# A change to a kernel

A Trainium2 kernel in Tile. Each change is traced through the code before it is run; then its result is given, and at the end why.

## The inputs

From the reference program:

~~~python
D_MODEL = 1024
BATCH = 1
SEQ = 512
DEPTH = 1
DEC_BATCH = 8
DEC_SEQ = 8
PAST_LEN = 4096
PAGE_SIZE = 128
D_MIX = D_MODEL
LRU_WIDTH = D_MIX // 2
LRU_HEADS = 8
LRU_HEAD_DIM = LRU_WIDTH // LRU_HEADS
LRU_C = 8.0
CONV_W = 4
POOL_WIDTH = D_MIX - LRU_WIDTH
POOL_WINDOWS = (2, 4, 8, 16)
POOL_GROUPS = len(POOL_WINDOWS)
POOL_GROUP_DIM = POOL_WIDTH // POOL_GROUPS
POOL_MAX = max(POOL_WINDOWS)
D_FF = 2816
MEM_LEN = 256
XA_HEADS = 4
XA_HEAD_DIM = D_MODEL // XA_HEADS
EPS = 1e-6
kernel_name = "hymba_rglru_pool_macaron_memxattn_step"
~~~

The reference program's inputs, by name, type and shape:

~~~text
x_prompt: float32 [1, 512, 1024]
x_sample: float32 [8, 8, 1024]
mem_prompt: float32 [1, 256, 1024]
state_conv: float32 [1, 8, 3, 512]
state_lru: float32 [1, 8, 512]
state_pool: float32 [1, 8, 15, 512]
cache_mem_k: float32 [1, 8, 256, 4, 256]
cache_mem_v: float32 [1, 8, 256, 4, 256]
ffn1_norm: float32 [1, 1024]
ffn1_w_gate: float32 [1, 1024, 2816]
ffn1_w_up: float32 [1, 1024, 2816]
ffn1_w_down: float32 [1, 2816, 1024]
mix_norm: float32 [1, 1024]
w_in: float32 [1, 1024, 1536]
conv_w: float32 [1, 4, 512]
conv_b: float32 [1, 512]
lru_wa: float32 [1, 8, 64, 64]
lru_ba: float32 [1, 512]
lru_wx: float32 [1, 8, 64, 64]
lru_bx: float32 [1, 512]
lru_lambda: float32 [1, 512]
pool_w: float32 [1, 4, 128, 128]
pool_scale: float32 [1, 512]
w_out: float32 [1, 1024, 1024]
xattn_norm: float32 [1, 1024]
mem_norm: float32 [1, 1024]
xattn_wq: float32 [1, 1024, 1024]
xattn_wk: float32 [1, 1024, 1024]
xattn_wv: float32 [1, 1024, 1024]
xattn_wo: float32 [1, 1024, 1024]
ffn2_norm: float32 [1, 1024]
ffn2_w_gate: float32 [1, 1024, 2816]
ffn2_w_up: float32 [1, 1024, 2816]
ffn2_w_down: float32 [1, 2816, 1024]
final_norm: float32 [1024]
~~~

## The kernel

This version passes the check below. Parts that the changes do not touch are left out, as marked.

~~~python
from collections import deque
from contextlib import ExitStack
import concourse.bass as bass
import concourse.tile as tile
from concourse import mybir
from concourse.masks import make_identity
from concourse._compat import with_exitstack
F32 = mybir.dt.float32
F32R = mybir.dt.float32r
AF = mybir.ActivationFunctionType
ALU = mybir.AluOpType
AX = mybir.AxisListType
PSUM = bass.MemoryType.PSUM
P = 128
DC = 8
TP, TS = 512, 64
T = TP + TS
HT = T // 2
# ... lines 19 to 21 left out
PLAIN = (16, 2), (18, 4)
NQ = DC // 2
TAIL = ((0, 320), (320, T))
WARM = 6
WRB, WSB = 6, 4
KP = DC // 2
N11, N12, N21, N22, T1, T2, T3 = range(7)
T4 = N12
LC = 4
NB, ST = 8, 8
CW = 4
CS = TP + CW - 1
CE = CS + NB * (ST + CW - 1)
CN = CE - (CW - 1)
LB, PB = 12, 4
PW = 15
PS = TP + PW
PE_ = PS + NB * (ST + PW)
WINS = (2, 4, 8, 16)
# ... lines 41 to 46 stand in the diff
    ("g1", 8), ("gm", 8), ("gx", 8), ("g2", 8), ("gf", 8), ("gk", 8),
    ("cw", 16), ("cb", 4), ("ba", 4), ("bx", 4), ("lam", 4), ("ps", 4), ("ic", 15),
):
    _C[_name] = _n
    _n += _w
NCONST = _n
NSTATE = LC * NB * 3 + LC * NB + LC * NB * PW
O_PC, O_SC = 0, 12
O_PL, O_SL = 108, 112
O_PP, O_SP = 144, 204
NSMALL = 684
@with_exitstack
def hybrid_step(ctx, tc, a):
    nc = tc.nc
    v, s, te = nc.vector, nc.scalar, nc.tensor
    const = ctx.enter_context(tc.tile_pool(name="const", bufs=1))
    wp = ctx.enter_context(tc.tile_pool(name="wp", bufs=WSB))
    rows = ctx.enter_context(tc.tile_pool(name="rows", bufs=2))
    now, ends = {}, {}
    def begin(name, **kw):
        cm = tc.tile_pool(name=name, reuse_waits="tile", **{"bufs": 1, **kw})
        now[name] = cm.__enter__()
        ends[name] = cm
        return now[name]
    def end(*names):
        for name in names:
            ends.pop(name).__exit__(None, None, None)
            now.pop(name)
    def f(ap):
        return ap.bitcast(F32)
    def halves(ap):
        return ap.rearrange("p (h n) -> p h n", h=2)
    def bank(name):
        return now["ps"].tile([P, 2, 512], F32, tag="ps", bufs=4, name=name)
    cst = const.tile([P, NCONST], F32, name="cst")
    nc.scalar.dma_start(cst, a["consts"])
    def col(name, i=0):
        c = _C[name] + i
        return cst[:, c:c + 1]
    x = const.tile([P, DC, T], F32, name="x")
    pair_ = const.tile([P, 2], F32, name="ones")
    ones, eps = pair_[:, 0:1], pair_[:, 1:2]
    v.memset(ones, 1.0 / (DC * P))
    v.memset(eps, EPS)
    ident = const.tile([P, P], F32, name="ident")
    make_identity(nc, ident)
# ... lines 93 to 102 stand in the diff
    def after_(i, j):
        tc.add_manual_dep(i.ins, j.ins.name, mybir.DependencyInfo(
            mybir.DependencyClass.NoSync, mybir.DependencyReason.DATA), reason="order")
    def mm(*args, **kw):
        i = te.matmul(*args, **kw)
        latest[0] = i.ins
        if "ff" in now:
            if chain[0] is not None:
                tc.add_manual_dep(i.ins, chain[0].name, mybir.DependencyInfo(
                    mybir.DependencyClass.NoSync, mybir.DependencyReason.DATA), reason="order")
            chain[0] = i.ins
        return i
    warm = now["ff"].tile([P, 512], F32, tag="u", bufs=2, name="warm")
    for _ in range(WARM):
# ... lines 117 to 124 left out
    def background(n=1):
        for _ in range(min(n, len(jobs) + len(added))):
# ... lines 127 to 138 left out
    def split(hi, lo, src, scale=None):
        if scale is None:
            i = cast[0] = s.copy(hi, src)
            if first[0] is not None:
                after_(i, first[0])
            return v.tensor_tensor(out=lo, in0=src, in1=f(hi), op=ALU.subtract)
        s.activation(hi, src, AF.Copy, scale=scale)
        return v.scalar_tensor_tensor(out=lo, in0=src, scalar=scale, in1=f(hi), op0=ALU.mult, op1=ALU.subtract)
    def panel(dram, n, m, name, behind=None, load_behind=None):
        raw = wp.tile([P, n, m], F32, tag="wr", bufs=WRB, name=f"wr_{name}")
        i = nc.sync.dma_start(raw, dram)
        if load_behind is not None:
            after_(i, load_behind)
        hi = wp.tile([P, n, m], F32R, tag="wh", name=f"wh_{name}")
        lo = wp.tile([P, n, m], F32R, tag="wl", name=f"wl_{name}")
        i = split(hi, lo, raw)
        if behind is not None:
            after_(i, behind)
        return hi, lo
    def mm3(out, w, xx, first, last):
        (wh, wl), (xh, xl) = w, xx
        steps = ((wh, xh), (wh, xl), (wl, xh))
        for i, (lhs, rhs) in enumerate(steps):
            for o, r in zip(out, rhs):
                mm(o, lhsT=lhs, rhs=r, start=first and i == 0, stop=last and i == 2)
    def outs(ps, n=HT):
        return [ps[:, h, :n] for h in range(2)]
    def project(ps, w, xx, order=range(DC), hs=(0, 1), first=True, last=True):
        order = list(order)
        for i, k in enumerate(order):
            mm3([ps[:, h, :HT] for h in hs], (w[0][:, k, :], w[1][:, k, :]),
                [[t[:, k, h * HT:(h + 1) * HT] for h in hs] for t in xx],
                first and i == 0, last and i == len(order) - 1)
    def operand(name, pool):
        return [pool.tile([P, DC, T], F32R, tag="A", bufs=2, name=f"{name}{i}") for i in "hl"]
    class Norm:
        def __init__(self, gain, name, pool):
            self.gain, self.name = gain, name
            self.xx = operand(name, pool)
            self.acc = rows.tile([P, T], F32, tag="acc", bufs=1, name=f"acc_{name}")
        def split(self, j):
            split(self.xx[0][:, j, :], self.xx[1][:, j, :], x[:, j, :], col(self.gain, j))
        def add(self, j):
            self.split(j)
            square_sum(self.acc, j)
        def start(self, ps):
            self.q = row_factor([self.acc], self.name, ps[:, 1, :])
        def rstd(self):
            return spread(self.q, self.name)
        def rstd_wide(self):
            return row_factor_wide(self.acc, self.name)
    def square_sum(acc, j, c0=0, c1=T):
        if j == 0:
            s.activation(acc[:, c0:c1], x[:, j, c0:c1], AF.Square)
        else:
            sq = rows.tile([P, T], F32, tag="sq", name="sq")[:, :c1 - c0]
            s.activation(sq, x[:, j, c0:c1], AF.Square)
            v.tensor_add(acc[:, c0:c1], acc[:, c0:c1], sq)
# ... lines 197 to 199 left out
    def row_factor(accs, name, ps, n=T, parts=2):
# ... lines 201 to 203 left out
        u, y, q = (rows.tile([P, 8], F32, tag=f"rf{i}", bufs=1, name=f"rf{i}_{name}")[:, :k] for i in range(3))
        for i, o in enumerate(offs):
            for j, part in enumerate(accs):
# ... lines 207 to 211 left out
    def rsqrt(q, u, y):
        v.reciprocal(q, y)
        v.scalar_tensor_tensor(out=y, in0=u, scalar=-0.5, in1=q, op0=ALU.mult, op1=ALU.mult)
        v.tensor_mul(y, y, q)
        return v.scalar_tensor_tensor(out=q, in0=y, scalar=1.5, in1=q, op0=ALU.add, op1=ALU.mult)
    def row_factor_wide(acc, name, n=T):
        h = n // 2
        ps = bank(f"mw_{name}")
        r = rows.tile([P, n], F32, tag=f"rstd{n}", bufs=1, name=f"rstd_{name}")
        parts_ = [rows.tile([P, T], F32R, tag="sq", name=f"acc{q}_{name}")[:, :n] for q in "hl"]
        split(*parts_, acc)
        for i in range(2):
            for k, q in enumerate(parts_):
                te.matmul(ps[:, i, :h], lhsT=mean, rhs=q[:, i * h:(i + 1) * h], start=k == 0, stop=k == 1)
        u, y = (rows.tile([P, T], F32, tag="sq", name=f"{q}_{name}")[:, :n] for q in ("var", "t"))
        v.tensor_scalar(halves(u), ps[:, :, :h], EPS, None, op0=ALU.add)
# ... lines 228 to 231 left out
        v.tensor_scalar(y, y, -0.5, 1.5, op0=ALU.mult, op1=ALU.add)
        v.tensor_mul(r, r, y)
        return r
    def spread(q, name, n=T):
        h = n // 2
        pr = bank(f"rs_{name}")
        for i, o in enumerate(blocks(n)):
            te.matmul(pr[:, o // h, o % h:o % h + P], lhsT=q[:, i:i + 1].to_broadcast([P, P]), rhs=ident,
                      start=True, stop=True)
        r = rows.tile([P, n], F32, tag=f"rstd{n}", bufs=1, name=f"rstd_{name}")
# ... lines 242 to 250 stand in the diff
            return self.xx[q][p // 2][:, p % 2, b, :]
        def split(self, j):
            b = N11 + 2 * (j % 2)
            hi, lo = (q[j // 4][:, j // 2 % 2, b:b + 2, :] for q in self.xx)
            split(hi, lo, halves(x[:, j, :]), ncol(self.gain, j))
        def sums(self, p, t):
            hi, lo = (q[p // 2][:, p % 2] for q in self.xx)
            c1, c2 = 2 * p, 2 * p + 1
            x11, x12 = (x[:, c1, h * HT:(h + 1) * HT] for h in range(2))
            x22 = x[:, c2, HT:]
            b = halves(rows.tile([P, T], F32, tag="sq", name=f"b_{self.name}{p}"))
            b12, b22 = b[:, 0, :], b[:, 1, :]
            t1, t2, t3 = (t[:, i, :] for i in range(3))
            s.activation(b12, x12, AF.Copy, scale=col(self.gain, c1))
            s.activation(b22, x22, AF.Copy, scale=col(self.gain, c2))
            v.scalar_tensor_tensor(out=t1, in0=x11, scalar=ncol(self.gain, c1), in1=b12, op0=ALU.mult, op1=ALU.add)
            v.tensor_sub(t2, b22, t1)
            v.tensor_sub(t3, b12, b22)
            split(hi[:, T1:T3 + 1, :], lo[:, T1:T3 + 1, :], t)
        def last(self, i, t):
            self.last_sum(i, t)
            self.last_split(i, t)
        def last_split(self, i, t):
            hi, lo = (q[i] for q in self.xx)
            split(hi[:, :, T4, :], lo[:, :, T4, :], t)
        def last_sum(self, i, t):
            hi, lo = (q[i] for q in self.xx)
            for k in range(2):
                c2 = 4 * i + 2 * k + 1
                v.scalar_tensor_tensor(out=t[:, k, :], in0=x[:, c2, :HT], scalar=col(self.gain, c2),
                                       in1=f(hi[:, k, T2, :]), op0=ALU.mult, op1=ALU.subtract)
            v.tensor_sub(t, t, f(lo[:, :, T2, :]))
    def product(out, w, n, b, start):
        for k in range(KP):
            for i, (qw, qx) in enumerate(((0, 0), (0, 1), (1, 0))):
                mm(out, lhsT=w(qw, k), rhs=n.part(qx, k, b), start=start and k == 0 and i == 0,
                   stop=k == KP - 1 and i == 2, skip_group_check=True)
    def ffn(name, n, fp, turn, plain, head=False):
        wstd, wgu, wq, wd = (a[f"{name}_{q}"] for q in ("s", "gu", "d", "dp"))
        def single(tag, nm_):
            return now["ff"].tile([P, 512], F32, tag=tag, bufs={"u": 2, "d": 4}.get(tag, 1), name=nm_)
        def small_tile(nm_):
            return fp.tile([P, HT], F32, tag="pc", bufs=2, name=nm_)
        def full_tile(nm_):
            return fp.tile([P, T], F32, tag="e", bufs=3, name=nm_)
        def raw_tile(nm_):
            return wp.tile([P, 2, KP, P], F32, tag="wr", bufs=WRB, name=nm_)
        def std(ps, w, ks):
            for k in ks:
                mm3(ps, (w[0][:, k, :], w[1][:, k, :]),
                    [[n.part(q, k // 2, N11 + 2 * (k % 2) + h) for h in range(2)] for q in range(2)],
# ... lines 302 to 306 left out
        def pieces(ps, sb):
            return [(q[:, :HT], sb[:, h * HT:(h + 1) * HT]) for h, q in enumerate(ps)]
        def cols(ps):
            return [q[:, :HT] for q in ps]
        def std_out(i, pg, pu):
            e = full_tile("e")
            for (p, q), (_, rr) in zip(pieces(pg, e), pieces(pg, r)):
# ... lines 314 to 316 left out
            for p, q in pieces(pu, e):
                v.scalar_tensor_tensor(out=q, in0=p, scalar=-1.0, in1=q, op0=ALU.mult, op1=ALU.mult)
            raw[i] = e
        raws, W = {}, {}
        out_ = [None]
        def parts_of(src, nm_):
            w = [wp.tile([P, 2, KP, P], F32R, tag=tag, name=f"{tag}_{nm_}") for tag in ("wh", "wl")]
            split(*w, src)
            if out_[0] is not None and nm_ == "e":
                after_(cast[0], out_[0])
            return [lambda q, k, i=i: w[q][:, i, k, :] for i in range(2)]
        def load_11(f, behind=None):
            if f < FFC:
                raws[f] = [raw_tile("r0")]
                i = nc.sync.dma_start(raws[f][0], wgu[f - plain, :, 0:2])
                if behind is not None:
                    after_(i, behind)
        def load_12(f, behind=None):
            if f < FFC:
                raws[f].append(raw_tile("r1"))
                i = nc.sync.dma_start(raws[f][1][:, 0], wgu[f - plain, :, 2])
                if behind is not None:
                    after_(i, behind)
        def sum_eh(f):
            if f < FFC:
                r0, r1 = raws[f]
                i = v.tensor_add(r1[:, 1], r0[:, 0], r0[:, 1])
                if head and f == plain:
                    after_(i, row_done)
                nc.gpsimd.dma_start(r0[:, 0], wgu[f - plain, :, 3], accum_op=ALU.add)
        def load_22(f):
            if f < FFC:
                raw22[f] = wp.tile([P, KP, P], F32, tag="wr", bufs=WRB, name="r22")
                nc.sync.dma_start(raw22[f], wgu[f - plain, :, 3])
        def prepare_e(f):
            if f < FFC:
                W[f] = {}
                W[f]["E"], W[f]["11"] = parts_of(raws[f][0], "e")
        def prepare_g(f):
            if f < FFC:
                r0, r1 = raws[f]
                v.tensor_add(r0[:, 1], r0[:, 1], r0[:, 0])
                v.tensor_add(r0[:, 0], r0[:, 1], r1[:, 0])
                W[f]["G"], W[f]["F"] = parts_of(r0, "g")
        def prepare_h(f):
            if f < FFC:
                W[f]["12"], W[f]["H"] = parts_of(raws.pop(f)[1], "h")
        def prepare_22(f):
            w = [wp.tile([P, KP, P], F32R, tag=tag, name=f"{tag}_22") for tag in ("wh", "wl")]
            split(*w, raw22.pop(f))
            W[f]["22"] = lambda q, k: w[q][:, k, :]
        steps = deque()
        panels = [(gi, j) for gi in range(len(PLAIN)) for j in range(DC)]
        fetched, wdown = {}, {}
        def fetch(i):
            if i < len(panels) and i not in fetched:
                gi, j = panels[i]
                c0, fg = PLAIN[gi]
                c0 -= PLAIN[0][0]
                fetched[i] = wp.tile([P, fg, P], F32, tag="wr", bufs=WRB, name=f"wr_d{j}")
                nc.sync.dma_start(fetched[i], wd[j, :, c0:c0 + fg, :])
        def make(i, pool=None):
            if i < len(panels) and i not in wdown:
# ... lines 380 to 384 left out
                    w = [pool.tile([P, PLAIN[gi][1], P], F32R, name=f"t{q}{j}") for q in "hl"]
                split(*w, fetched[i])
                wdown[i] = w
        def down(gi, after=None):
# ... lines 389 to 404 left out
                    add = rows.tile([P, T], F32, tag="sq", name="add")
# ... lines 406 to 484 left out
        def quick(g):
# ... lines 486 to 494 left out
            def s11(i):
                ensure(4 * i + 2)
                ps[i] = cols([single("d", q) for q in ("dU", "dC", "dA", "dD")])
                U, C, A, D = ps[i]
                put(i, "11", N11, U, True)
                s.copy(A, U)
            def sE(i):
                U, C, A, D = ps[i]
                put(i, "E", T1, C, True)
                t = halves(rows.tile([P, T], F32, tag="acc", bufs=1, name="add_e"))
# ... lines 505 to 508 left out
            def sF(i):
                ensure(4 * i + 3)
                U, C, A, D = ps[i]
                put(i, "F", T2, U, False)
                s.copy(D, U)
            def s12(i):
                U, C, A, D = ps[i]
                put(i, "12", N21, A, False)
                ps[i, 1] = rows.tile([P, T], F32, tag="sq", name="add_1")
                take(ps[i, 1][:, :HT], A, -1)
            def sH(i):
                ensure(4 * i + 4)
                U, C, A, D = ps[i]
                put(i, "H", T3, U, False)
                ps[i, 2] = rows.tile([P, T], F32, tag="sq", name="add_2")
                take(ps[i, 2][:, HT:], U, 1)
            def sG(i):
                ensure(4 * i + 5)
                U, C, A, D = ps[i]
# ... lines 528 to 531 left out
            def s22(i):
                U, C, A, D = ps[i]
# ... lines 534 to 571 left out
            ms = rows.tile([P, T], F32, tag="acc", bufs=1, name=f"ms_{n.name}")[:, :5]
# ... lines 573 to 595 left out
        for i, c0, m, o in moves:
# ... lines 597 to 631 left out
        before = None
        def fill():
            go(1)
        def finish_chunk(c):
            w, U, g = c
# ... lines 637 to 648 left out
        for f in range(plain, FFC):
            w = W[f]
            U, C, A = (single(tag, f"p{tag}")[:, :HT] for tag in "uca")
# ... lines 652 to 722 left out
        after = turn()
# ... lines 724 to 734 left out
        i = s.activation(rows.tile([P, T], F32, tag="acc", bufs=1, name="table")[:, :1], ones, AF.Sqrt)
        after_(i, cast[0])
        ws = [wdown[gi * DC + j] for j in range(DC)]
        acc = rows.tile([P, T], F32, tag="acc", bufs=1, name="acc_f")
# ... lines 739 to 748 left out
        for c0, c1 in TAIL:
            late = []
            for j in range(DC):
# ... lines 752 to 767 left out
                else:
                    sq = rows.tile([P, T], F32, tag="sq", name="sq")[:, :c1 - c0]
# ... lines 770 to 808 left out
    if True:
# ... lines 810 to 818 left out
        for c0, c1 in ((0, 2 * LC), (2 * LC, 3 * LC)):
            gw = wp.tile([P, c1 - c0, P], F32, tag="wr", bufs=WRB, name="gw")
# ... lines 821 to 825 left out
        c8, e1, t1, z, z2 = (tiny(q) for q in ("c8", "e1", "t1", "z", "z2"))
# ... lines 827 to 829 left out
        v.tensor_scalar(t1, t1, 0.0, None, op0=ALU.max)
# ... lines 831 to 868 left out
        def lru_in(c):
            u = mp.tile([P, CE], F32, tag="u", bufs=2, name=f"u{c}")
            g_.memset(u[:, 0:CW - 1], 0.0)
            g_.tensor_copy(seqs(u, CS, ST + CW - 1, 0, CW - 1), st_conv[:, c])
            evict(u, CW - 1, ST + CW - 1, CW - 1, ps["l", c])
            g_.tensor_copy(small_view(O_PC, c, 3), u[:, TP:TP + 3])
            g_.tensor_copy(small_view(O_SC, c, NB, 3), seqs(u, CS, ST + CW - 1, ST, 3))
            us[c] = u
        def lru_conv(c):
            u = us[c]
            uc = ltemp(f"uc{c}")
            s.activation(uc, u[:, 0:CN], AF.Identity, scale=col("cw", c), bias=col("cb", c))
            for k in range(1, CW):
                v.scalar_tensor_tensor(out=uc, in0=u[:, k:k + CN], scalar=col("cw", k * LC + c), in1=uc,
                                       op0=ALU.mult, op1=ALU.add)
            uch, ucl = ltemp(f"uch{c}", F32R), ltemp(f"ucl{c}", F32R)
            split(uch, ucl, uc)
            ucs[c] = uc, uch, ucl
        CH = CN // 2
        def lru_gates(c):
            uc, *ux = ucs[c]
            ri[c] = []
            for k, bias in ((0, "ba"), (LC, "bx")):
                pg = bank(f"pg{c}_{k}")
                mm3(outs(pg, CH), (gwh[:, k + c, :], gwl[:, k + c, :]),
                    [[q[:, h * CH:(h + 1) * CH] for h in range(2)] for q in ux], True, True)
                g = ltemp(f"ri{k}_{c}")
                s.activation(halves(g), pg[:, :, :CH], AF.Sigmoid, bias=col(bias, c))
                ri[c].append(g)
            v.tensor_mul(ri[c][1], ri[c][1], uc)
        def lru_scan(cs):
            for c in cs:
# ... lines 901 to 905 left out
                s.activation(m, aa, AF.Square)
                v.scalar_tensor_tensor(out=rg, in0=m, scalar=1.0, in1=rg, op0=ALU.add, op1=ALU.mult)
                v.tensor_scalar(rg, rg, -1.0, 0.0, op0=ALU.mult, op1=ALU.max)
                v.memset(seqs(aa, TP, ST + CW - 1, CW - 2, 1), 0.0)
                aas[c] = aa
            for c in cs:
# ... lines 912 to 914 left out
                v.tensor_copy(seqs(m, TP, ST + CW - 1, CW - 2, 1), st_lru[:, c, :].unsqueeze(2))
                v.tensor_tensor_scan(h, aas[c], m, 0.0, op0=ALU.mult, op1=ALU.add)
                g_.tensor_copy(small_view(O_PL, c, 1), h[:, TP - 1:TP])
                g_.tensor_copy(small_view(O_SL, c, NB, 1), seqs(h, TP, ST + CW - 1, ST + CW - 2, 1))
                hs[c] = h
        def pool_in(c):
            e = ptemp(PE_, f"pe{c}")
            g_.memset(e[:, 0:PW], 0.0)
            g_.tensor_copy(seqs(e, PS, ST + PW, 0, PW), st_pool[:, c])
            evict(e, PW, ST + PW, PW, ps["p", c])
            g_.tensor_copy(small_view(O_PP, c, PW), e[:, TP:TP + PW])
            g_.tensor_copy(small_view(O_SP, c, NB, PW), seqs(e, PS, ST + PW, ST, PW))
            es[c] = e
        def pool_delta(c):
            e, win = es[c], WINS[c]
            cur, n = e, 1
            while n < win:
                q = ptemp(PE_, f"pq{c}_{n}")
# ... lines 933 to 936 left out
            d = rows.tile([P, T], F32, tag="sq", name=f"pd{c}")
            v.scalar_tensor_tensor(out=d[:, :TP], in0=cur[:, PW:PS], scalar=1.0 / win, in1=e[:, PW:PS],
                                   op0=ALU.mult, op1=ALU.subtract)
            v.scalar_tensor_tensor(out=d[:, TP:].rearrange("p (b k) -> p b k", k=ST),
                                   in0=seqs(cur, PS, ST + PW, PW, ST), scalar=1.0 / win,
                                   in1=seqs(e, PS, ST + PW, PW, ST), op0=ALU.mult, op1=ALU.subtract)
            t = mp.tile([P, PW], F32, tag="pt", name=f"pt{c}")
            v.tensor_mul(t[:, :win - 1], cur[:, PW:PW + win - 1], cst[:, _C["ic"]:_C["ic"] + win - 1])
            v.tensor_sub(d[:, :win - 1], t[:, :win - 1], e[:, PW:PW + win - 1])
            split(*es[c], d)
        def pool_out(c):
            po = bank(f"po{c}")
            mm3(outs(po), (gwh[:, 2 * LC + c, :], gwl[:, 2 * LC + c, :]),
                [[q[:, h * HT:(h + 1) * HT] for h in range(2)] for q in es[c]], True, True)
            split(halves(yy[0][:, LC + c, :]), halves(yy[1][:, LC + c, :]), po[:, :, :HT], col("ps", c))
        def gate_in(c):
            gs[c] = ltemp(f"g{c}")[:, :T]
            return v.tensor_mul(halves(gs[c]), ps["g", c][:, :, :HT], halves(r))
        def gate_out(c):
            g = gs[c]
            v.tensor_mul(g[:, :TP], g[:, :TP], hs[c][:, :TP])
            q = g[:, TP:].rearrange("p (b k) -> p b k", k=ST)
            v.tensor_mul(q, q, seqs(hs[c], TP, ST + CW - 1, CW - 1, ST))
            split(yy[0][:, c, :], yy[1][:, c, :], g)
# ... lines 961 to 963 left out
        r = nm.rstd()
# ... lines 965 to 987 left out
        lru_gates(3)
        lru_scan((2, 3))
        pool_out(3)
        proj("g", 3)
        gate_in(3)
        for c in range(LC):
            i = s.activation(gs[c], gs[c], AF.Gelu_apprx_tanh)
            if c > 1:
                after_(i, roots[-1])
        for c in range(LC):
# ... lines 998 to 1018 stand in the diff
            project(*wos[j], yy, range(LC, DC), last=False)
            if j < 2:
                continue
            for i in range(3) if j == 2 else (j,):
# ... lines 1023 to 1028 stand in the diff
            if j == 5:
# ... lines 1030 to 1054 stand in the diff
            for k in range(DC):
# ... lines 1056 to 1083 stand in the diff
        c0 = 8 * ML
        pst = at[:, c0:c0 + 2 * ML].rearrange("p (g n) -> p g n", n=ML)
        pss = at[:, c0 + 2 * ML:c0 + 4 * ML].rearrange("p (g m n) -> p g m n", g=2, m=2)
        so = [at[:, c0 + (4 + i) * HD:c0 + (5 + i) * HD] for i in range(4)]
        def mem_v(h):
            ps = bank(f"v{h}")
            for half in range(2):
                w = panel(a["wv"][h, :, half * 4:half * 4 + 4, :], 4, HD, "v")
                for k in range(4):
                    kd = half * 4 + k
                    for m in range(2):
                        ms = slice(m * P, (m + 1) * P)
                        steps = ((mh, 0), (mh, 1), (ml, 0))
                        for i, (lhs, wi) in enumerate(steps):
                            te.matmul(ps[:, m, :HD], lhsT=lhs[:, kd, ms], rhs=w[wi][:, k, :],
                                      start=kd == 0 and i == 0, stop=kd == DC - 1 and i == 2)
            hs_ = slice(h * HD, (h + 1) * HD)
            split(vv[:, 0, :, hs_], vv[:, 1, :, hs_], ps[:, :, :HD])
            o = xtemp(2 * HD, f"vo{h}").rearrange("p (m n) -> p m n", m=2)
            return lambda: (v.tensor_copy(o, ps[:, :, :HD]), nc.scalar.dma_start(a["o_v"][:, :, hs_], o))
        def softmax(pt, ps, n, name):
            mx = xp.tile([P, 4], F32, tag="mx", bufs=2, name=f"mx{name}")
            sm = xp.tile([P, 4], F32, tag="sm", bufs=2, name=f"sm{name}")
            v.tensor_reduce(out=mx[:, :n], in_=ps, op=ALU.max, axis=AX.X)
            v.tensor_scalar(mx[:, :n], mx[:, :n], -(HD ** -0.5), None, op0=ALU.mult)
            for i in range(n):
                s.activation(pt[:, i, :], ps[:, i, :], AF.Exp, bias=mx[:, i:i + 1], scale=HD ** -0.5,
                             accum_out=sm[:, i:i + 1])
            v.reciprocal(sm[:, :n], sm[:, :n])
            for i in range(n):
                v.tensor_scalar(pt[:, i, :], pt[:, i, :], sm[:, i:i + 1], None, op0=ALU.mult)
        def prompt_scores(h):
            ps = bank(f"s{h}")
            pv = ps.rearrange("p a (b n) -> p (a b) n", n=ML)
            for t in range(4):
                tsl = slice(t * P, (t + 1) * P)
                for e in range(2):
                    j = 2 * h + e
                    mm3([pv[:, t, :]], (qq[0][:, j, tsl], qq[1][:, j, tsl]),
                        [[kk[:, 0, j, :]], [kk[:, 1, j, :]]], e == 0, e == 1)
            softmax(prob[h % 2], pv, 4, f"p{h}")
        pps = {}
        def prompt_turn(h):
            pt = prob[h % 2]
            tp = bank(f"t{h}")
# ... lines 1129 to 1135 stand in the diff
        def prompt_values(h):
            pp = pps[h]
            po = bank(f"o{h}")
            for e in range(2):
                j = 2 * h + e
                for m in range(2):
                    hs_ = slice(j * P, (j + 1) * P)
                    mm3([po[:, e, :]], (vv[:, 0, m, hs_], vv[:, 1, m, hs_]),
                        [[pp[:, 0, m, :]], [pp[:, 1, m, :]]], m == 0, m == 1)
                split(qq[0][:, j, :TP], qq[1][:, j, :TP], po[:, e, :])
        def sample_turn():
            tp = bank("st")
            for g in range(2):
                for m in range(2):
                    te.transpose(tp[:, g, m * P:(m + 1) * P], pst[:, g, m * P:(m + 1) * P], ident)
            v.tensor_copy(pss, tp[:, :, :2 * P].rearrange("p g (m n) -> p g m n", m=2))
        def sample_values(b):
            g, q = divmod(b, 4)
            ps = bank(f"sv{b}")
            for m in range(2):
                t = wp.tile([P, XH * HD], F32, tag=("wh", "wl")[m], name=f"cv{b}{m}")
                nc.sync.dma_start(t, a["cv"][b, m])
                for h in range(XH):
                    te.matmul(ps[h * 32:(h + 1) * 32, 0, :HD], lhsT=pss[:, g, m, q * 32:(q + 1) * 32],
                              rhs=t[:, h * HD:(h + 1) * HD], start=m == 0, stop=m == 1)
            s.copy(so[b % 4], ps[:, 0, :HD])
        def sample_back(b):
            for e in range(2):
                te.transpose(ot[:, e, (b % 4) * P:(b % 4 + 1) * P], so[b % 4][:, e * P:(e + 1) * P], ident)
        def sample_out(g):
            for e in range(2):
                for hl in range(XH):
                    src = ot[:, e, :].rearrange("p (b n) -> p b n", b=4)[:, :, hl * 40:hl * 40 + ST]
                    c0 = TP + g * 4 * ST
                    dst = [q[:, 2 * hl + e, c0:c0 + 4 * ST].rearrange("p (b k) -> p b k", k=ST) for q in qq]
                    split(dst[0], dst[1], src)
        wos = [None] * DC
        def ahead(j):
            wos[j] = wos[j] or (bank(f"xo{j}"), panel(a["wo"][j], DC, P, "x"))
        def out(j, ks, hs, first, last):
# ... lines 1176 to 1182 stand in the diff
        sample_turn()
        prompt_turn(0)
        copy()
        sample_values(0)
        for h in range(1, XH):
            sample_values(2 * h - 1)
            prompt_values(h - 1)
            if h == 2:
                ot = bank("ot0")
                for b in range(4):
                    sample_back(b)
# ... lines 1194 to 1196 left out
            if h < XH - 1:
                copy = mem_v(h + 1)
                prompt_turn(h)
                copy()
                if h == XH - 2:
                    first[0] = cast[0]
        sample_values(7)
        out(0, range(6), (0,), True, False)
        ot = bank("ot1")
        for b in range(4, 8):
            sample_back(b)
        sample_out(1)
        prompt_turn(3)
# ... lines 1210 to 1216 stand in the diff
                out(j, range(6), (1,), True, False)
                out(j, range(6, 8), (0, 1), False, True)
            else:
                out(j, range(8), (0, 1), True, True)
            if j < DC - 1:
                ahead(j + 1)
            ps = wos[j][0]
            v.tensor_add(halves(x[:, j, :]), ps[:, :, :HT], halves(x[:, j, :]))
            n2.add(j)
            if j % 2:
                n2.sums(j // 2, now["r1"].tile([P, 3, HT], F32, tag="A", bufs=2, name=f"t_n2{j}"))
    assert not jobs and not added
    end("r2", "r1", "ps")
    begin("ff", space=PSUM)
    def to_tail():
        end("s2")
        begin("tail")
    ffn("f2", n2, begin("f2", side="right"), to_tail, STD[1])
    end("f2", "tail", "ff")
_OUTS = {
    "o_y": (P, DC, T),
    "o_small": (P, NSMALL),
    "o_k": (P, DC, ML),
    "o_v": (P, 2, XH * HD),
}
def _inputs(i):
    import numpy as np
    def panels(w, m=P):
        k, n = w.shape
        return w.reshape(k // P, P, n // m, m).transpose(2, 1, 0, 3)
    def chunks(w):
        w = w.reshape(*w.shape[:-1], -1, P)
        return np.moveaxis(w, (-1, -2), (0, 1))
    def flat(w):
        return w.reshape(P, -1)
    i = {k: np.asarray(q) for k, q in i.items()}
    l0 = {k: q[0] for k, q in i.items() if not k.startswith(("x_", "mem_prompt", "final"))}
    out = {}
    xs = np.concatenate([i["x_prompt"][0], i["x_sample"].reshape(TS, DC * P)], axis=0)
    out["xT"] = chunks(xs)
    out["xs"] = xs
    out["memT"] = chunks(i["mem_prompt"][0])
    inv = np.broadcast_to(1.0 / np.arange(1, PW + 1, dtype=np.float32), (P, PW))
    out["consts"] = np.concatenate(
        [flat(chunks(q)) for q in (l0["ffn1_norm"], l0["mix_norm"], l0["xattn_norm"], l0["ffn2_norm"],
                                   i["final_norm"], l0["mem_norm"])]
        + [flat(chunks(l0["conv_w"]).transpose(0, 2, 1))]
        + [flat(chunks(l0[q])) for q in ("conv_b", "lru_ba", "lru_bx", "lru_lambda", "pool_scale")]
        + [inv], axis=1)
    out["states"] = np.concatenate(
        [flat(chunks(l0["state_conv"])), flat(chunks(l0["state_lru"])), flat(chunks(l0["state_pool"]))], axis=1)
# ... lines 1268 to 1273 left out
    gw = np.concatenate([diag(l0["lru_wa"]), diag(l0["lru_wx"]), l0["pool_w"]], axis=0)
    out["gw"] = gw.transpose(1, 0, 2)
    for n in (1, 2):
        gu = np.stack([panels(l0[f"ffn{n}_w_{q}"]) for q in ("gate", "up")], axis=1)
        m = STD[n - 1]
        out[f"f{n}_s"] = gu[:m]
        gu = gu[m:].reshape(FFC - m, 2, P, KP, 2, P).transpose(0, 2, 1, 4, 3, 5)
        out[f"f{n}_gu"] = gu.reshape(FFC - m, P, 4, KP, P)[:, :, [2, 0, 1, 3]]
        order = [2, 0, 1, 3] if n == 1 else [3, 0, 1, 2]
        wd, c = panels(l0[f"ffn{n}_w_down"]), 4 * FAST
        out[f"f{n}_dp"] = wd[:, :, c:]
        wd = wd[:, :, :c].reshape(NQ, 2, P, FAST, 2, 2, P).transpose(3, 0, 2, 1, 5, 4, 6)
# ... lines 1286 to 1292 stand in the diff
    ck = l0["cache_mem_k"].reshape(2, 4, ML, DC, P)
    out["ck"] = ck.transpose(0, 3, 4, 1, 2)
    out["cv"] = l0["cache_mem_v"].reshape(NB, 2, P, XH * HD)
    return {k: np.ascontiguousarray(q) for k, q in out.items()}
def _outputs(o):
    import numpy as np
    y = o["o_y"].transpose(2, 1, 0).reshape(T, DC * P)
    sm = o["o_small"]
    def rows_(lo, n, lead):
        q = sm[:, lo:lo + n].reshape(P, LC, *lead)
        return np.moveaxis(q, (0, 1), (-1, -2)).reshape(*lead, LC * P)
    k = o["o_k"].transpose(2, 1, 0).reshape(1, 1, ML, XH, HD)
    vv = o["o_v"].transpose(1, 0, 2).reshape(1, 1, ML, XH, HD)
    return (
        y[:TP].reshape(1, TP, DC * P), y[TP:].reshape(NB, ST, DC * P),
        rows_(O_PC, 12, (3,))[None, None], rows_(O_PL, 4, ())[None, None], rows_(O_PP, 60, (PW,))[None, None],
        k, vv,
        rows_(O_SC, 96, (NB, 3))[None], rows_(O_SL, 32, (NB,))[None], rows_(O_SP, 480, (NB, PW))[None],
# ... lines 1311 to 1325 left out
~~~

## The check

Each version is built for the chip and then run in the instruction-level simulator with its race detector on. The run must end, and the outputs must be finite and agree with the reference within bounds. A version can fail by a data race, a semaphore race, a deadlock, NaN or inf, wrong values, a read of memory that it has not written, or a refusal by the build. The simulator fills memory that was never written with NaN and refuses most reads of bytes that still belong to an earlier tile. Tile gives a tile its slot at its first write; tiles of one tag take their slots in the order in which the code first writes them, while other ready work may be reordered; a deadlock over slots is found when the kernel is built.

## Change 1, to the kernel above

~~~diff
--- before.py
+++ after.py
@@ -41,6 +41,7 @@
 ML = 256
 XH, HD = 4, 256
 EPS = 1e-6
+NEG = {"g1": 0, "g2": 1, "gx": 0}
 _C = {}
 _n = 0
 for _name, _w in (
@@ -93,10 +94,12 @@
     mean = const.tile([P, P], F32R, name="mean")
     v.tensor_scalar(mean, ident, 0.0, 1.0 / (DC * P), op0=ALU.mult, op1=ALU.add)
     neg = const.tile([P, 2, DC], F32, name="neg")
-    for i, name in enumerate(("g1", "g2")):
-        v.tensor_scalar(neg[:, i, :], cst[:, _C[name]:_C[name] + DC], -1.0, None, op0=ALU.mult)
+    def negate(*names):
+        for name in names:
+            v.tensor_scalar(neg[:, NEG[name], :], cst[:, _C[name]:_C[name] + DC], -1.0, None, op0=ALU.mult)
+    negate("g1", "g2")
     def ncol(name, i=0):
-        return neg[:, ("g1", "g2").index(name), i:i + 1]
+        return neg[:, NEG[name], i:i + 1]
     s.activation(rows.tile([P, T], F32, tag="acc", bufs=1, name="table")[:, :1], ones, AF.Sqrt)
     begin("ff", space=PSUM)
     chain, latest = [None], [None]
@@ -242,9 +245,9 @@
         s.copy(halves(r), pr[:, :, :h])
         return r
     class HalfNorm(Norm):
-        def __init__(self, gain, name, pool, acc=True):
+        def __init__(self, gain, name, pool, acc=True, tiles=None):
             self.gain, self.name = gain, name
-            self.xx = [[pool.tile([P, 2, 7, HT], F32R, tag="S", bufs=4, name=f"{name}{q}{i}") for i in range(2)]
+            self.xx = tiles or [[pool.tile([P, 2, 7, HT], F32R, tag="S", bufs=4, name=f"{name}{q}{i}") for i in range(2)]
                        for q in "hl"]
             self.acc = rows.tile([P, T], F32, tag="acc", bufs=1, name=f"acc_{name}") if acc else None
         def part(self, q, p, b):
@@ -998,21 +1001,31 @@
             gate_out(c)
     nc.sync.dma_start(a["o_small"], small)
     end("mix")
-    nx = Norm("gx", "nx", now["r1"])
-    xp = begin("xa")
+    negate("gx")
+    xl, xp = begin("xl"), begin("xa")
+    spare = [now["r1"].tile([P, DC * T], F32R, tag="A", bufs=2, name=f"nx{i}0") for i in "hl"]
+    nx = HalfNorm("gx", "nx", None, tiles=[
+        [q[:, :14 * HT].rearrange("p (a b n) -> p a b n", a=2, b=7),
+         xl.tile([P, 4096], F32R, tag="S", bufs=2, name=f"nx{i}1")[:, :14 * HT].rearrange(
+             "p (a b n) -> p a b n", a=2, b=7)] for i, q in zip("hl", spare)])
     if True:
         def xtemp(n, name):
-            return xp.tile([P, n], F32, tag="q", bufs=3, name=name)
-        mem = xp.tile([P, DC, ML], F32, tag="B8", bufs=3, name="mem")
-        nc.sync.dma_start(mem, a["memT"])
+            return rows.tile([P, T], F32, tag="sq", name=name)[:, :n]
+        memh = [wp.tile([P, DC // 2, ML], F32, tag="wr", bufs=WRB, name=f"mem{i}") for i in range(2)]
+        mem = [memh[i // 4][:, i % 4, :] for i in range(DC)]
+        for i in range(2):
+            nc.sync.dma_start(memh[i], a["memT"][:, 4 * i:4 * i + 4, :])
         macc = xp.tile([P, ML], F32, name="macc")
         def mem_square(j):
             if j == 0:
-                s.activation(macc, mem[:, j, :], AF.Square)
+                s.activation(macc, mem[j], AF.Square)
             else:
                 sq = rows.tile([P, ML], F32, tag="sq", name="msq")
-                s.activation(sq, mem[:, j, :], AF.Square)
+                s.activation(sq, mem[j], AF.Square)
                 v.tensor_add(macc, macc, sq)
+        def halves_sums(i):
+            t = wp.tile([P, 2, KP, P], F32, tag="wr", bufs=WRB, name=f"t_nx{i}").rearrange("p a k n -> p (a k n)")
+            nx.sums(i, t[:, :3 * HT].rearrange("p (a n) -> p a n", a=3))
         wos = []
         for j in range(DC):
             wos.append((bank(f"wo{j}"), panel(a["w_out"][j], DC, P, "o", freed if j else None)))
@@ -1023,6 +1036,8 @@
                 project(*wos[i], yy, range(LC), first=False)
                 v.tensor_add(halves(x[:, i, :]), wos[i][0][:, :, :HT], halves(x[:, i, :]))
                 nx.add(i)
+                if i in (1, 3):
+                    halves_sums(i // 2)
             for i in range(3 * j - 6, min(3 * j - 3, DC)):
                 mem_square(i)
             background()
@@ -1030,25 +1045,18 @@
                 mq = row_factor([macc], "mem", wos[j][0][:, 1, :], ML)
             if j == 6:
                 mr = spread(mq, "mem", ML)
-                mh, ml = (xp.tile([P, DC, ML], F32R, tag="B8", bufs=3, name=f"m{q}") for q in "hl")
+                mh, ml = (xp.tile([P, DC, ML], F32R, name=f"m{q}") for q in "hl")
                 for i in range(DC):
-                    v.scalar_tensor_tensor(out=mem[:, i, :], in0=mem[:, i, :], scalar=col("gk", i), in1=mr,
+                    v.scalar_tensor_tensor(out=mem[i], in0=mem[i], scalar=col("gk", i), in1=mr,
                                            op0=ALU.mult, op1=ALU.mult)
-                    split(mh[:, i, :], ml[:, i, :], mem[:, i, :])
-        z = xp.tile([P, NB, DC, 4 * ST], F32, name="z")
-        nc.gpsimd.memset(z, 0.0)
+                    split(mh[:, i, :], ml[:, i, :], mem[i])
         qq = operand("q", now["r2"])
         kk = xp.tile([P, 2, DC, ML], F32R, name="kk")
-        qs = {}
-        def query(j):
-            qs[j] = bank(f"q{j}")
-            project(qs[j], panel(a["wq"][j], DC, P, "q"), nx.xx)
-        def query_out(j):
-            q = xtemp(T, f"q{j}")
-            v.tensor_mul(halves(q), qs[j][:, :, :HT], halves(r))
-            split(qq[0][:, j, :TP], qq[1][:, j, :TP], q[:, :TP])
-            h = j // 2
-            v.tensor_copy(z[:, :, j, h * ST:(h + 1) * ST], q[:, TP:].rearrange("p (b k) -> p b k", k=ST))
+        zs = {}
+        def clear(p):
+            zs[p] = f(spare[p % 2])[:, 14 * HT:14 * HT + 2 * NB * 4 * ST].rearrange(
+                "p (b e k) -> p b e k", b=NB, e=2)
+            nc.gpsimd.memset(zs[p], 0.0)
         def mem_k(j):
             w = panel(a["wk"][j], DC, P, "k")
             ps = bank(f"k{j}")
@@ -1056,28 +1064,110 @@
                 mm3([ps[:, 0, :ML]], (w[0][:, k, :], w[1][:, k, :]), [[mh[:, k, :]], [ml[:, k, :]]],
                     k == 0, k == DC - 1)
             split(kk[:, 0, j, :], kk[:, 1, j, :], ps[:, 0, :ML])
-            o = xtemp(ML, f"ko{j}")
+            o = f(qq[0])[:, j, :ML]
             s.copy(o, ps[:, 0, :ML])
             nc.scalar.dma_start(a["o_k"][:, j, :], o)
             return ps
-        def sample_scores(*js):
-            for j in js:
-                for g in range(2):
-                    t = wp.tile([P, 4, ML], F32, tag=("wh", "wl")[g], name=f"ck{g}{j}")
+        def sample_scores(js, to):
+            for j, tiles in zip(js, to):
+                for g, t in enumerate(tiles):
                     nc.sync.dma_start(t, a["ck"][g, j])
                     for b in range(4):
-                        te.matmul(sps[b * 32:(b + 1) * 32, g, :ML], lhsT=z[:, 4 * g + b, j, :], rhs=t[:, b, :],
-                                      start=j == 0, stop=j == DC - 1)
+                        te.matmul(sps[b * 32:(b + 1) * 32, g, :ML], lhsT=zs[j // 2][:, 4 * g + b, j % 2, :],
+                                  rhs=t[:, b, :], start=j == 0, stop=j == DC - 1)
+        def in_weights(j):
+            return [wp.tile([P, 4, ML], F32, tag=("wh", "wl")[g], name=f"ck{g}{j}") for g in range(2)]
+        def in_queries(j):
+            return [f(q)[:, j:j + 2, :].rearrange("p c n -> p (c n)")[:, :4 * ML].rearrange("p (b n) -> p b n", b=4)
+                    for q in qq]
+        raws, W = {}, {}
+        def load_q(p):
+            if p < KP:
+                r0, r1 = (wp.tile([P, 2, KP, P], F32, tag="wr", bufs=WRB, name=f"q{i}_{p}") for i in "01")
+                r2 = wp.tile([P, KP, P], F32, tag="wr", bufs=WRB, name=f"q2_{p}")
+                nc.sync.dma_start(r0, a["wqs"][p, :, 0:2])
+                nc.sync.dma_start(r2, a["wqs"][p, :, 3])
+                nc.sync.dma_start(r1[:, 0], a["wqs"][p, :, 2])
+                raws[p] = r0, r1, r2
+        def pair_of(src, nm_):
+            w = [wp.tile([P, 2, KP, P], F32R, tag=tag, name=f"{tag}_q{nm_}") for tag in ("wh", "wl")]
+            split(*w, src)
+            return [lambda q, k, i=i: w[q][:, i, k, :] for i in range(2)]
+        def prepare_q(p, what):
+            if p >= KP:
+                return
+            r0, r1, r2 = raws[p]
+            w = W.setdefault(p, {})
+            if what == "e":
+                v.tensor_add(r1[:, 1], r0[:, 0], r0[:, 1])
+                v.tensor_add(r0[:, 0], r0[:, 0], r2)
+                w["E"], w["11"] = pair_of(r0, "e")
+            elif what == "g":
+                v.tensor_add(r0[:, 1], r0[:, 1], r0[:, 0])
+                v.tensor_add(r0[:, 0], r0[:, 1], r1[:, 0])
+                w["G"], w["F"] = pair_of(r0, "g")
+            elif what == "h":
+                w["12"], w["H"] = pair_of(r1, "h")
+            else:
+                t = [wp.tile([P, KP, P], F32R, tag=tag, name=f"{tag}_q22") for tag in ("wh", "wl")]
+                split(*t, r2)
+                w["22"] = lambda q, k: t[q][:, k, :]
+                del raws[p]
+        def query_out(q, j):
+            split(qq[0][:, j, :TP], qq[1][:, j, :TP], q[:, :TP])
+            h = j // 2
+            v.tensor_copy(zs[h][:, :, j % 2, h * ST:(h + 1) * ST], q[:, TP:].rearrange("p (b k) -> p b k", k=ST))
+        def query(p):
+            w = W[p]
+            clear(p)
+            t0, t1 = bank(f"qu{p}"), bank(f"qc{p}")
+            U, A, C = t0[:, 0, :HT], t0[:, 1, :HT], t1[:, 0, :HT]
+            q0, q1 = (xtemp(T, f"q{2 * p + e}") for e in range(2))
+            product(U, w["11"], nx, N11, True)
+            s.copy(q0[:, :HT], U)
+            prepare_q(p, "h")
+            product(C, w["E"], nx, T1, True)
+            s.copy(q1[:, HT:], C)
+            prepare_q(p, "22")
+            if p:
+                sample_scores((2 * p - 2, 2 * p - 1),
+                              (in_queries(6), in_queries(4) if p < 3 else in_weights(2 * p - 1)))
+            product(U, w["F"], nx, T2, False)
+            s.copy(q0[:, HT:], U)
+            product(A, w["12"], nx, N21, True)
+            v.tensor_add(q0[:, :HT], A, q0[:, :HT])
+            load_q(p + 2)
+            product(U, w["H"], nx, T3, False)
+            v.tensor_add(q1[:, HT:], U, q1[:, HT:])
+            product(C, w["G"], nx, N22, False)
+            v.tensor_add(q0[:, HT:], C, q0[:, HT:])
+            v.scalar_tensor_tensor(out=q0, in0=q0, scalar=-1.0, in1=r, op0=ALU.mult, op1=ALU.mult)
+            query_out(q0, 2 * p)
+            prepare_q(p + 1, "e")
+            if p == 0:
+                for i in range(2):
+                    nx.last(i, halves(rows.tile([P, T], F32, tag="sq", name=f"t4_nx{i}")))
+            prepare_q(p + 1, "g")
+            product(U, w["22"], nx, T4, False)
+            v.tensor_mul(q1[:, HT:], q1[:, HT:], r[:, HT:])
+            v.tensor_mul(q1[:, :HT], U, r[:, :HT])
+            query_out(q1, 2 * p + 1)
         for j in range(DC):
             mem_k(j)
             if j == 2:
                 r = nx.rstd_wide()
+            if j in (1, 3):
+                halves_sums(j // 2 + 2)
+            if j == 4:
+                load_q(0)
+            if j == 5:
+                load_q(1)
+            if j == 6:
+                prepare_q(0, "e")
+        prepare_q(0, "g")
         sps = bank("ss")
-        for j in range(DC):
-            query(j)
-            query_out(j)
-            if j and j % 2 == 0:
-                sample_scores(j - 2, j - 1)
+        for p in range(KP):
+            query(p)
         vv = now["r1"].tile([P, 2, 2, XH * HD], F32R, tag="A", bufs=2, name="vv")
         at = now["r1"].tile([P, DC * T], F32, tag="A", bufs=2, name="at")
         prob = [at[:, i * 4 * ML:(i + 1) * 4 * ML].rearrange("p (t n) -> p t n", n=ML) for i in range(2)]
@@ -1129,7 +1219,7 @@
             for m in range(2):
                 for t in range(4):
                     te.transpose(tp[:, m, t * P:(t + 1) * P], pt[:, t, m * P:(m + 1) * P], ident)
-            pp = xp.tile([P, 2, 2, TP], F32R, tag="B8", bufs=3, name=f"pp{h}")
+            pp = xl.tile([P, 2, 2, TP], F32R, tag="S", bufs=2, name=f"pp{h}")
             for m in range(2):
                 split(pp[:, 0, m], pp[:, 1, m], tp[:, m])
             pps[h] = pp
@@ -1176,7 +1266,7 @@
             ahead(j)
             project(*wos[j], qq, ks, hs, first, last)
         mem_v(0)()
-        sample_scores(DC - 2, DC - 1)
+        sample_scores((DC - 2, DC - 1), (in_weights(DC - 2), in_weights(DC - 1)))
         softmax(pst, sps[:, :, :ML], 2, "s")
         prompt_scores(0)
         copy = mem_v(1)
@@ -1210,7 +1300,7 @@
         out(1, range(6), (0,), True, False)
         prompt_values(3)
         first[0] = None
-        end("xa")
+        end("xa", "xl")
         n2 = HalfNorm("g2", "n2", begin("s2"))
         for j in range(DC):
             if j < 2:
@@ -1286,7 +1376,8 @@
         out[f"f{n}_d"] = wd.reshape(FAST, NQ, P, 4, 2, P)[:, :, :, order]
     out["w_in"] = panels(l0["w_in"])
     out["w_out"] = panels(l0["w_out"])
-    out["wq"] = panels(l0["xattn_wq"])
+    q = panels(l0["xattn_wq"]).reshape(KP, 2, P, KP, 2, P).transpose(0, 2, 1, 4, 3, 5)
+    out["wqs"] = q.reshape(KP, P, 4, KP, P)[:, :, [2, 0, 1, 3]]
     out["wk"] = panels(l0["xattn_wk"])
     out["wv"] = panels(l0["xattn_wv"], HD)
     out["wo"] = panels(l0["xattn_wo"])
~~~

### Trace

1. Hunks in order.
- `NEG` maps "gx" to row 0 of `neg`, and `negate`/`ncol` use it.
- `HalfNorm` accepts ready-made `tiles`.
- After `end("mix")`, row 0 is rewritten. Pools `xl` (tag "S", bufs 2) and `xa` open, two `spare` tiles take r1 tag "A", and `nx` becomes a HalfNorm. `xtemp` moves to rows "sq", and mem moves to two "wr" tiles.
- The w_out loop gains `halves_sums(0)` and `halves_sums(1)`.
- `mh`/`ml` leave tag "B8". `z` becomes `zs[p]` in the ends of the spares. The k staging moves into `qq[0]`.
- `sample_scores` takes its target tiles. The wq projection becomes seven products over "wr"/"wh"/"wl" tiles.
- The mem_k loop gains `halves_sums`, `load_q` and `prepare_q`.
- `pp` moves to `xl` "S". The host array `wqs` replaces `wq`.

2. `neg` row 0. "g1" is read only by the first ffn's norm, and `negate("gx")` is written before `nx`'s first `ncol`. The write follows earlier reads as a tracked dependency, so this is sound.

3. Shapes. A spare is 8*576 = 4608 elements. The norm takes 14*288 = 4032, and `zs` takes 4032..4544, inside the tile. The `xl` tile has 4096 >= 4032. `halves_sums` uses 3*288 = 864 of 1024. `in_queries` takes 1024 of 2*576 = 1152. All of them fit.

4. Is the algebra right? `wqs` holds index 2*e+kpar reordered by [2,0,1,3], giving A21, A11, A12, A22.
- `load_q` puts (A21,A11) in r0, A22 in r2 and A12 in r1[:,0].
- `prepare_q` "e" makes H = A11+A21 and E = A21+A22. "g" makes F = A11+E and G = F+A12.
- Moving blocks are N = -X, T1 = X12-X11, T2 = X22-T1, T3 = X12-X22, T4 = X21-T2.
- q0 left = A11·N11 + A12·N21, the negated result.
- q0 right = 11·N11 + F·T2 + E·T1 + G·N22. The X11 terms are -A11+F-E = 0, and the X12 terms are -F+E = -A11. The X22 terms are F-G = -A12. This is again the negated result.
- `scalar=-1.0` with `r` restores the sign of q0.
- q1 right = 11·N11+F·T2+H·T3+E·T1. X11: -A11+F-E = 0. X12: -F+H+E = A21. X22: F-H = A22. Correct.
- q1 left adds A22·T4. X11: -A11+F-A22 = A21. X21: A22. X12: -F+H+A22 = 0. Correct.

5. PSUM. U and A are the two banks of `t0`, and C is in `t1`. U starts with "11" (start True), then F, H and 22 continue with start False. Nothing else starts in that bank, so the bits stay set, as the Trainium skill's PSUM page requires. Each VectorE instruction has at most one PSUM input. `sps` plus two query tiles leaves one of the four bufs.

6. Could `zs` lose data? `clear(2)` reuses spare[0]. The reads of zs[0] are issued in query(1), before it. zs[3] sits in spare[1] and is read after `mem_v(0)`. `vv` can take spare[0]'s slot, which is free after the j=4,5 scores in query(3). `at` is first written by `softmax(pst…)`, after `sample_scores((6, 7))`. No loss appears.

7. `in_queries` overwrites chunks 6,7 and 4,5 of `qq`. Query p writes chunks 2p and 2p+1. At p=2 chunks 4,5 are loaded and read before `query_out` writes them. At p=3 only chunks 6,7 are used, with `in_weights(5)` for the second. The o_k staging readers are tracked. Sample columns are written later by `sample_out`.

8. "sq" has two bufs: q0, q1, then `t4_nx0` and `t4_nx1` in query(0). q0 is finished at `query_out(q0, 0)`. q1 stays live until U has "22", which needs T4. Both t4 tiles can pass in turn through q0's slot if slots come from a free pool, so this is not certain to block.

9. "wr" has `WRB` = 6 slots. Trace the mem_k loop.
- memh0 and memh1 end with the mem scaling at the w_out loop's j=6. `halves_sums` tiles end with their own split.
- j=4: mem_k(4)'s raw panel is released by its split. `load_q(0)` then first-writes r0_0, r2_0 and r1_0.
- j=5: mem_k(5)'s panel comes and goes. `load_q(1)` then first-writes r0_1, r2_1 and r1_1. All six slots are now held.
- j=6: `mem_k(6)` calls `panel`, whose `raw = wp.tile(..., tag="wr", bufs=WRB…)` is a seventh tile, written by `nc.sync.dma_start(raw, dram)`.

10. Can any of the six be released before that write?
- r0_0 is last read in `prepare_q(0, "g")`, which stands after the loop.
- r1_0 is last read by "h" and r2_0 by "22", both inside query(0).
- The three tiles of pair 1 are read later still, from `prepare_q(p + 1, "e")` on.
So the raw tile of wk[6] needs work that stands later in the code.

11. Could the scheduler pull that work ahead? `prepare_q(0, "e")` and "g" write new "wh" and "wl" tiles through `pair_of`. `mem_k(6)` first-writes its own "wh"/"wl" tiles earlier in code order, and those come from the blocked raw panel. First writes of one tag keep code order, so E's and G's "wh" wait for wk[6]'s "wh". That waits for its raw, and raw waits for r0_0, which waits for G's split. The cycle is closed. Nor can wk[6]'s raw overtake `load_q(1)`, since "wr" keeps the same order. No schedule escapes.

12. Remaining places. `pp` has two "S" slots, and pp(h-1) is consumed before pp(h) is made. xa/xl change by +49152 for xl, mh and ml, and by -39680 for q, B8 and z, so +9472 bytes. The total cannot be formed from the printed lines. F32 writes into F32R tiles (`zs`, the k staging, the `ck` loads) are read back as F32. The Trainium skill states no rule against them.

13. Weighing. The arithmetic, banks and lifetimes hold. The "wr" count of six held tiles plus one more is certain on every schedule, and slot allocation at build meets it. A space or dtype refusal is only a possibility beside it. The forecast is a deadlock over "wr" at mem_k(6).

Verdict before the run: it deadlocks (chance of passing: 4 in 100).

### Result

The version deadlocked.

~~~text
DeadlockException: Deadlock detected!
Tile wr_k_6995 (needed by I-6996, InstDMACopy from kernel.py::152) is waiting for a slot of tag 'wr' of pool 'wp' (bufs=6); all of that tag's slots are held by q0_0_6948, q0_1_6989, q1_0_6949, q1_1_6990, q2_0_6950, q2_1_6991.
If the tiles on a line above must be live at the same time, raise bufs= for their tag or give some of them another tag.
  line 1413, in kernel: with tile.TileContext(nc) as tc:
~~~

## Trying a fix

Steps 9 to 11 found this fault. The message's `wr_k_6995` is wk[6]'s raw panel, and its holders `q0_0`, `q1_0`, `q2_0`, `q0_1`, `q1_1`, `q2_1` are the two `load_q` triples filling `bufs=6`. The second triple must come after the last `mem_k` panel.

~~~diff
--- before.py
+++ after.py
@@ -1161,5 +1161,5 @@
             if j == 4:
                 load_q(0)
-            if j == 5:
+            if j == DC - 1:
                 load_q(1)
             if j == 6:
~~~

With pair 1 loaded after `mem_k(7)`, the panels of wk[5] to wk[7] share three slots beside pair 0. Pair 1 then fills the six. `load_q(2)` stands after the "g", "h" and "22" splits of pair 0, and `load_q(3)` after those of pair 1, so both find three slots. "wh" and "wl" reach four held tiles, which fits. The unprinted SBUF total and the F32 views of F32R tiles remain risks, but smaller ones. Chance of passing: 82 in 100.

The patched version was refused by the build.

~~~text
DOES NOT COMPILE: [INTERNAL_ERROR] [NCC_INLA001] Unhandled exception with message: === BIR verification failed ===
Reason: Instruction output is consumed by FP32r matmult I-7083 but is not rounded to FP32r
Instruction: I-7178
Opcode: TensorCopy
Instruction Source: (TensorCopy: I-7178)Source Kernel "kernel:"File "kernel.py",line 1119
Output index: 0
Argument AP:
Access Pattern: [[4608,128],[64,8],[1,8]]
Offset: 4032
Memory Location: {nxh0_6145}@SB<0,210912>(128x18432)#Internal DebugInfo: <nxh0_6145||[128, 4608]>
[cut]
~~~

### A second try, on top of the first

The first fault is gone: `wr` no longer deadlocks, and a fault that it hid now shows. The build refuses TensorCopy I-7178, the sample copy in `query_out`. It writes an F32 view at offset 4032 of `nxh0`, an F32R tile that FP32r matmul I-7083 consumes. Offset 4032 is `14 * HT`, past the norm's blocks, so disjoint columns do not excuse an unrounded output. The line at fault is `zs[p] = f(spare[p % 2])...`. The same slip stands in `o = f(qq[0])[:, j, :ML]`, written by `s.copy`, and in `in_queries`, written by DMA. A repair needs F32 storage without rounding the queries. Tag "acc" has 576 elements, needs 512, and is free after `rstd_wide`. Its single slot lets `clear(p)` run only after the previous pair's scores, so it is written there. "sq" serves the k staging, "wh"/"wl" the keys.

~~~diff
--- before.py
+++ after.py
@@ -1055,5 +1055,5 @@
         zs = {}
         def clear(p):
-            zs[p] = f(spare[p % 2])[:, 14 * HT:14 * HT + 2 * NB * 4 * ST].rearrange(
+            zs[p] = rows.tile([P, T], F32, tag="acc", bufs=1, name=f"z{p}")[:, :2 * NB * 4 * ST].rearrange(
                 "p (b e k) -> p b e k", b=NB, e=2)
             nc.gpsimd.memset(zs[p], 0.0)
@@ -1065,5 +1065,5 @@
                     k == 0, k == DC - 1)
             split(kk[:, 0, j, :], kk[:, 1, j, :], ps[:, 0, :ML])
-            o = f(qq[0])[:, j, :ML]
+            o = xtemp(ML, f"ko{j}")
             s.copy(o, ps[:, 0, :ML])
             nc.scalar.dma_start(a["o_k"][:, j, :], o)
@@ -1078,7 +1078,4 @@
         def in_weights(j):
             return [wp.tile([P, 4, ML], F32, tag=("wh", "wl")[g], name=f"ck{g}{j}") for g in range(2)]
-        def in_queries(j):
-            return [f(q)[:, j:j + 2, :].rearrange("p c n -> p (c n)")[:, :4 * ML].rearrange("p (b n) -> p b n", b=4)
-                    for q in qq]
         raws, W = {}, {}
         def load_q(p):
@@ -1120,5 +1117,4 @@
         def query(p):
             w = W[p]
-            clear(p)
             t0, t1 = bank(f"qu{p}"), bank(f"qc{p}")
             U, A, C = t0[:, 0, :HT], t0[:, 1, :HT], t1[:, 0, :HT]
@@ -1131,6 +1127,6 @@
             prepare_q(p, "22")
             if p:
-                sample_scores((2 * p - 2, 2 * p - 1),
-                              (in_queries(6), in_queries(4) if p < 3 else in_weights(2 * p - 1)))
+                sample_scores((2 * p - 2, 2 * p - 1), (in_weights(2 * p - 2), in_weights(2 * p - 1)))
+            clear(p)
             product(U, w["F"], nx, T2, False)
             s.copy(q0[:, HT:], U)
~~~

No printed F32 write into an F32R tile remains, and no tag grows, so the space total stays. `zs[p]` takes the "acc" slot after the scores of pair p-1 have been read. The key tiles follow the "22" split in "wh" and "wl". The first can take the slot of "e", whose products stand before it, and the next can follow it. An unseen "acc" user, another verifier rule or a race that the refusals hid could still fail it. Chance of passing: 80 in 100.

The patched version passed the check.

The run confirms the patched version in the simulator; it was not run on a chip. The patch cures both faults. It gives up the F32 storage in `spare` and `qq`, and the early `clear(p)`. The first try's "must come after the last `mem_k` panel" is too strong: beside pair 0, two of that triple's tiles would still leave the panel a slot. No run tested the `ko` and key-tile hunks alone, or the new place of `clear(p)` against the old one.

## Why change 1 failed

The deciding rule has two parts. Tiles of one tag are first written in code order, as the statement of the check says, and Tile frees a slot only when every access to its tile is done. Before the change, the raw panel of `wq` was released by its own split, so the loop held no "wr" tile for later work.

The second rule comes from the build's refusal: the output of a TensorCopy into a tile that an FP32r matmul consumes has to be rounded to FP32r, even where its columns lie outside those that the norm's products read. Before the change `z` was an F32 tile of its own, the k staging used the F32 tag "q", and the cached keys used F32 tiles of "wh" and "wl". The patched version returns all three to F32 tiles, so the queries in `zs` keep their F32 values.

On a chip. The build stops while the instructions are being ordered, so no program exists and nothing reaches a chip.

The trace in hindsight. The forecast was right about the first fault, and steps 9 to 11 decided it.

Step 12 set the F32 writes into F32R tiles aside because they are read back as F32, and step 13 called a dtype refusal only a possibility. The run of the first try shows that this reading does not protect `zs`: the build looks at how the output is written. The k staging and the `ck` loads were mended in the same patch, and no message named them.

Step 6 has one false clause: `vv` can take spare[0]'s slot, "which is free after the j=4,5 scores in query(3)". spare[0] also holds the first high half of `nx`, and `product(U, w["22"], nx, T4, False)` in `query(3)` reads it after those scores. The step's conclusion survives, since `vv` is first written in `mem_v(0)`, later in the code.

The algebra and the "sq" turns of step 8 agree with the passing run. That run also shows that the space suffices for the patched version, whose tags are no larger than those of the change.

To carry over. When a change prefetches tiles into a tag that a running loop also uses, count, at each request of the loop, the tiles already prefetched whose last reader stands after that request, add the loop's own tiles, and compare with `bufs`. Then check whether those readers need a tag order that is itself behind the blocked tile. When a change stores F32 data in the spare end of an F32R tile, check each writer of that tile as well as its readers.
